# A change to a kernel

A Trainium2 kernel in Tile for eight cores. Each change is traced through the code before it is run; then its result is given, and at the end why.

## The inputs

From the reference program:

~~~python
D_MODEL = 1024
BATCH = 1
SEQ = 512
DEPTH = 1
CTX_LEN = 256
GRID_W = 64
CHUNK = 128
ROWS_PER_CHUNK = CHUNK // GRID_W
EPS = 1e-6
SSD_HEAD_DIM = 64
SSD_HEADS = D_MODEL // SSD_HEAD_DIM
SSD_WIDTH = SSD_HEADS * SSD_HEAD_DIM
SSD_GROUPS = 4
SSD_STATE = 128
SSD_CONV = 3
DT_MIN = 0.001
DT_MAX = 0.1
GN = SSD_GROUPS * SSD_STATE
N_XBC = SSD_WIDTH + 2 * GN
N_SCAN = N_XBC + 2 * SSD_HEADS
MLP_WIDTH = D_MODEL
MLP_GROUP_DIM = 128
MLP_GROUPS = MLP_WIDTH // MLP_GROUP_DIM
N_IN = N_SCAN + SSD_WIDTH + 2 * MLP_WIDTH + 2 * D_MODEL
N_EXPERTS = 16
EXPERT_FF = D_MODEL
CAPACITY_FACTOR = 2
kernel_name = 'hybrid_ssd_gmlp_ecmoe_dit_prefix'
_first_inputs = setup_float32
_narrow_inputs = setup_float32
~~~

## The kernel

This version passes the check below. Parts that the changes do not touch are left out, as marked.

~~~python
from concourse import mybir
import concourse.bass as bass
from concourse.libnrt import PhysicalAddress, get_dma_mask_from_physical, logical_to_physical_core_id
from concourse.masks import make_identity
BF = mybir.dt.bfloat16
F32 = mybir.dt.float32
I32 = mybir.dt.int32
ACT = mybir.ActivationFunctionType
ALU = mybir.AluOpType
G8 = [list(range(8))]
CORES = ("core_a", "core_b", "hbm")
EPS = 1e-6
def input_shard_spec():
    return {
        "w_s": (None, CORES, None, None),
        "b_s": (None, CORES, None),
        "sgu_ln_w": (None, CORES),
        "sgu_ln_b": (None, CORES),
        "dt_bias": (None, None, CORES),
        "a_log": (None, None, CORES),
        "d_skip": (None, CORES),
        "w_gate": (None, CORES, None, None),
# ... lines 23 to 25 left out
def kernel(tc, ins, outs):
    nc = tc.nc
    V, S, T, GP, SY = nc.vector, nc.scalar, nc.tensor, nc.gpsimd, nc.sync
# ... lines 29 to 31 left out
    with es:
        cp = es.enter_context(tc.sbuf_pool(name="cp", bufs=1))
        op = es.enter_context(tc.sbuf_pool(name="op", bufs=1))
        pp = es.enter_context(tc.psum_pool(name="pp", bufs=8))
        def sb(name, shape, dt=BF):
            return cp.tile(shape, dt, name=name)
        def ov(name, shape, dt, off):
            return op.tile(shape, dt, name=name, offset=off)
        lim = {"r0": [12288, 36864], "r0z": [0, 12288], "r2": [65536, 98304], "r1b": [36864, 65536], "r4": [98304, 114688], "r0b": [32768, 36864], "r5": [114688, 131072]}
        def rg_(name, shape, dt=BF, reg="r2"):
            n = 4 if dt in (F32, I32) else 2
            for d in shape[1:]:
                n *= d
            n = (n + 31) // 32 * 32
            o = lim[reg][0]
            lim[reg][0] += n
            assert lim[reg][0] <= lim[reg][1], (name, lim[reg])
            return op.tile(shape, dt, name=name, offset=o)
        def ps(name, dt=F32):
            return pp.tile([128, 512] if dt == F32 else [128, 1024], dt, name=name, tag="b")
        dep = mybir.DependencyInfo(mybir.DependencyClass.Sync, mybir.DependencyReason.DATA)
        queued = []
        def wload(dst, src, after=None, depth=4):
            i = SY.dma_start(out=dst, in_=src)
            if after is not None:
                tc.add_manual_dep(i.ins, after.ins.name, dep, reason="paced load")
            if len(queued) >= depth:
                tc.add_manual_dep(i.ins, queued[-depth].ins.name, dep, reason="paced load")
            queued.append(i)
            return i
        ET = mybir.EngineType
        es.enter_context(tc.manual_schedule(engines={ET.PE, ET.Activation, ET.DVE, ET.Pool, ET.SP}))
        def exchange(dst, src, pattern, kind="repeat"):
            with tc.collective(replica_groups=G8, shared_outs=[dst], sems=1) as cc:
                (recv,) = cc.sems
                inc = cc.remote_dma_broadcast_einops(dst, src, remote_sem=recv, **{kind: pattern})
                cc.wait_inc(recv, inc, acquire=[dst])
        def rsqrt(o, i, scale):
            S.activation(o, i, ACT.Ln, scale=scale, bias=epst[:])
            S.activation(o, o, ACT.Exp, scale=-0.5)
        crow = sb("crow", [24, 128])
        vrow = sb("vrow", [12, 128])
        vrow2 = sb("vrow2", [24, 128])
        S.dma_start(out=crow[0:8, :], in_=ins["c"][0, :].rearrange("(k p) -> k p", p=128))
        S.dma_start(out=crow[8:16, :], in_=ins["c_ctx"][:].rearrange("(k p) -> k p", p=128))
        S.dma_start(out=crow[16:24, :], in_=ins["norm1_w"][0, :].rearrange("(k p) -> k p", p=128))
# ... lines 78 to 93 left out
        lnw = rg_("lnw", [1, 128])
        lnb = rg_("lnb", [128, 128])
        wsr = rg_("wsr", [128, 128])
        bsr = rg_("bsr", [1, 128])
        SY.dma_start(out=wsr[:], in_=ins["w_s"][0, 0])
        SY.dma_start(out=lnb[:], in_=ins["sgu_ln_b"][0, :].partition_broadcast(128))
        ident = sb("ident", [128, 128])
        make_identity(nc, ident[:])
        onesb = sb("onesb", [128, 128])
# ... lines 103 to 105 left out
        mhalf = sb("mhalf", [128, 1], F32)
        V.memset(mhalf[:], -0.5)
        epst = sb("epst", [128, 1], F32)
        V.memset(epst[:], EPS)
        def warm(n, pw=None):
            pw = pw or ps("pw")
            for _ in range(n):
                T.matmul(pw[:].rearrange("p (c i) -> p c i", c=4), onesb[:], ident[:].unsqueeze(1).to_broadcast([128, 4, 128]), start=True, stop=True)
        tri = sb("tri", [128, 4, 128], F32)
        for q, (cm, st, base) in enumerate([(-1, 1, 0), (1, -1, 0), (1, -1, -1), (-1, 1, -1)]):
# ... lines 116 to 126 left out
        GP.dma_start(out=dtb[:], in_=ins["dt_bias"][0].partition_broadcast(128))
        alog = sb("alog", [128, 2, 2])
        GP.dma_start(out=alog[:], in_=ins["a_log"][0].partition_broadcast(128))
# ... lines 130 to 136 left out
        def xstat(c):
            src = xt[c][:] if c < 4 else ct[c - 4][:]
            if c % 2 == 0:
                S.activation(junk[:], src, ACT.Square, accum_out=ssx[:, c:c + 1])
            else:
                V.scalar_tensor_tensor(junk2[:], src, 1.0, src, op0=ALU.mult, op1=ALU.mult, accum_out=ssx[:, c:c + 1])
        def xrs(c0, n=2):
            rsqrt(rsx[:, c0:c0 + n], ssx[:, c0:c0 + n], 1.0 / 1024)
        def xnorm(c0, n=2):
            for c in range(c0, c0 + n):
                if c < 4:
                    V.tensor_scalar_mul(dxh[:, c, :], ident[:], rsx[:, c:c + 1])
                    V.scalar_tensor_tensor(dxl[:, c, :], ident[:], rsx[:, c:c + 1], dxh[:, c, :], op0=ALU.mult, op1=ALU.subtract)
                else:
                    V.tensor_scalar_mul(xr[:, c - 4, :], ct[c - 4][:], rsx[:, c:c + 1])
# ... lines 152 to 173 left out
        def xtrans(c, ks):
            for k in ks:
                for q in range(2):
                    T.matmul(pxl[k][:, c * 128:c * 128 + 128], xt[c][:, k * 128:k * 128 + 128], (dxh, dxl)[q][:, c, :], start=(q == 0), stop=(q == 1))
# ... lines 178 to 203 left out
        wgab = ov("wgab", [128, 8, 256], BF, 36864 + 5 * 2048)
# ... lines 205 to 207 left out
        WXS, WB, WC, WV, WU, WZ = range(6)
# ... lines 209 to 213 left out
        for q in (WC, WZ, WV):
            wload(win[q][:], winv[:, :, bass.ds(offs[q], 128)])
        SY.dma_start(out=adab[:, 256:768], in_=ins["ada_b"][0:1, bass.ds(pid * 512 + 2048, 512)])
        for q in range(4):
            wload(ada2[:, q * 2:q * 2 + 2, :], adav[:, q * 2:q * 2 + 2, bass.ds(pid * 512 + 2048, 512)])
        wload(win[WU][:], winv[:, :, bass.ds(offs[WU], 128)])
        for q in range(2):
            wload(wgab[:, q * 4:q * 4 + 4, :], winv[:, q * 4:q * 4 + 4, bass.ds(pid * 256 + 5152, 256)])
        xown = sb("xown", [64, 1024])
        rwb = sb("rwb", [128, 8, 16])
        SY.dma_start(out=xown[:], in_=ins["x"][0, bass.ds(pid * 64, 64), :])
        SY.dma_start(out=rwb[:], in_=ins["router_w"][0].rearrange("(k p) n -> p k n", p=128))
        wpb = ov("wpb", [128, 8, 1024], BF, 98304)
        wpa = ov("wpa", [128, 8, 1024], BF, 114688)
        wo = ov("wo", [128, 8, 1024], BF, 131072)
        wg, wu, wd = [None] * 2, [None] * 2, [None] * 2
        wg[0], wu[0] = sb("wg0", [128, 8, 1024]), sb("wu0", [128, 8, 1024])
        def bigload(t, src):
            v = src.rearrange("(k p) n -> p k n", p=128)
            for k in range(8):
                wload(t[:, k, :], v[:, k, :])
        bigload(wpb, ins["w_pb"][0])
        bigload(wpa, ins["w_pa"][0])
        bigload(wo, ins["w_o"][0])
        bigload(wg[0], ins["w_gate"][0, 0])
        bigload(wu[0], ins["w_up"][0, 0])
        xstat(4)
        xstat(5)
        xrs(4)
# ... lines 243 to 247 left out
        pl0 = ps("pl0")
        vT2 = sb("vT2", [128, 24], F32)
        n2, nws, nwf = vT2[:, 0:8], vT2[:, 8:16], vT2[:, 16:24]
        dcol = vT[:, 20:21]
        diag = rg_("diag", [128, 9, 128])
        s1 = sb("s1", [128, 2, 8], F32)
        for l in range(2):
            V.scalar_tensor_tensor(s1[:, l, :], modv[:, 8:16, l], 1.0, n1, op0=ALU.add, op1=ALU.mult)
        xmL = [ov(f"xmL{k}", [128, 512], BF, 53248 + k * 1024) for k in range(8)]
        xmC = [ov(f"xmC{k}", [128, 256], BF, 61440 + k * 512) for k in range(8)]
        def xs_mm(k):
            T.matmul(pl0[:], win[WXS][:, k, :], xmL[k][:], start=(k == 0), stop=(k == 7))
# ... lines 260 to 274 left out
        negm = sb("negm", [128, 2, 128])
# ... lines 276 to 291 left out
        GP.dma_start(out=vrow2[0:8, :], in_=ins["norm2_w"][0, :].rearrange("(k p) -> k p", p=128))
        GP.dma_start(out=vrow2[8:16, :], in_=ins["ssd_norm_w"][0, :].rearrange("(k p) -> k p", p=128))
        GP.dma_start(out=vrow2[16:24, :], in_=ins["final_norm_w"][:].rearrange("(k p) -> k p", p=128))
        GP.dma_start(out=lnw[:], in_=ins["sgu_ln_w"][0:1, :])
        GP.dma_start(out=bsr[:], in_=ins["b_s"][0, 0:1, :])
# ... lines 297 to 300 left out
        xnorm(4)
        def inproj(w, name):
            pl = ps(name)
            for k in range(8):
                T.matmul(pl[:], win[w][:, k, :], xmL[k][:], start=(k == 0), stop=(k == 7))
            return pl
        def conv_mm(q):
            pcv = ps(f"pcv{q}")
            for t in range(3):
                T.matmul(pcv[:], diag[:, q * 3 + t, :], pre[:, q, t:t + 512], start=(t == 0), stop=(t == 2))
            return pcv
# ... lines 312 to 314 left out
        pl = inproj(WB, "pl1")
# ... lines 316 to 330 left out
        pl = inproj(WC, "pl2")
# ... lines 332 to 362 left out
        dgd = rg_("dgd", [128, 128])
        V.tensor_scalar_mul(dgd[:], ident[:], dcol)
        for q in range(9):
            V.tensor_scalar_mul(diag[:, q, :], ident[:], vT[:, 8 + q:9 + q])
        pa = ps("pa")
        for q in range(2):
            dq = (dAh, dAl)[q][:].rearrange("p d c h -> p (d c h)")
            for m in range(4):
                d = m % 2
                T.matmul(pa[:, m * 12:m * 12 + 12], mask[:, m, :], dq[:, d * 12:d * 12 + 12], start=(q == 0 and m == 0), stop=(q == 1), skip_group_check=True)
            T.matmul(pa[:, 48:72], onesb[:], dq, start=False, stop=(q == 1), skip_group_check=True)
        nacum = sb("nacum", [128, 2, 6, 2], F32)
        V.tensor_scalar_mul(nacum[:].rearrange("p d c h -> p (d c h)"), pa[:, 0:24], -1.0)
        wst = sb("wst", [128, 2, 6, 2], F32)
        wstf = wst[:].rearrange("p d c h -> p (d c h)")
        S.activation(wstf, pa[:, 24:48], ACT.Exp)
        cd = sb("cd", [128, 2, 6, 2], F32)
        S.activation(cd[:].rearrange("p d c h -> p (d c h)"), pa[:, 48:72], ACT.Exp)
        V.tensor_mul(wstf, wstf, dtvf)
        E = rg_("E", [128, 2, 2, 4, 128], BF, "r0")
        L = rg_("L", [128, 2, 2, 4, 128], BF, "r0")
        pbc = {}
        for d in range(2):
            for h in range(2):
                pb_ = ps(f"pbc{d}{h}")
                pbc[d, h] = pb_
                for c in range(4):
                    T.matmul(pb_[:, c * 128:c * 128 + 128], dAh[:, d, 2 + c, h:h + 1].to_broadcast([128, 128]), mask[:, d, :], start=(c == 0), stop=False, skip_group_check=True)
                    T.matmul(pb_[:, c * 128:c * 128 + 128], dAl[:, d, 2 + c, h:h + 1].to_broadcast([128, 128]), mask[:, d, :], start=False, stop=True, skip_group_check=True)
                S.activation(E[:, d, h].rearrange("p c i -> p (c i)"), pb_[:], ACT.Exp)
        pcv = [conv_mm(0), conv_mm(1)]
        for d in range(2):
            for h in range(2):
                pb_ = pbc[d, h]
                T.matmul(pb_[:].rearrange("p (c i) -> p c i", c=4), ident[:], negm[:, d:d + 1, :].to_broadcast([128, 4, 128]), start=False, stop=True, skip_group_check=True)
        for d in range(2):
            for h in range(2):
                pb_ = pbc[d, h]
                for c in range(4):
                    S.activation(L[:, d, h, c, :], pb_[:, c * 128:c * 128 + 128], ACT.Exp, bias=nacum[:, d, 2 + c, h:h + 1])
        pcv.append(conv_mm(2))
        S.preload_act_table_set("silu_and_others")
        for q in (2, 0, 1):
            S.activation(xbc[:, q, :], pcv[q][:], ACT.Silu, bias=vT[:, 17 + q:18 + q])
        pcc = ps("pcc")
        for q in range(2):
            for t in range(3):
                T.matmul(pcc[:, q * 256:q * 256 + 256], diag[:, q * 3 + t, :], prc[:, q, t:t + 256], start=(t == 0 and q == 0), stop=(t == 2), skip_group_check=True)
        for q in range(2):
            S.activation(xbcc[:, q, :], pcc[:, q * 256:q * 256 + 256], ACT.Silu, bias=vT[:, 17 + q:18 + q])
        pz = inproj(WZ, "pz")
        zs = rg_("zs", [128, 512])
        S.activation(zs[:], pz[:], ACT.Silu)
        S.preload_act_table_set("gelu_apprx_tanh_and_others")
        CT, BT, xsT = xbc[:, 2, :], xbc[:, 1, :], xbc[:, 0, :]
        pm2 = ps("pm2")
# ... lines 419 to 431 left out
        for c in range(4):
            for k in range(8):
                T.matmul(pvv[:, c * 128:c * 128 + 128], xmL[k][:, c * 128:c * 128 + 128], win[WV][:, k, :], start=(k == 0), stop=(k == 7))
        pcb = ps("pcb")
        for c in range(4):
            T.matmul(pcb[:, c * 128:c * 128 + 128], BT[:, c * 128:c * 128 + 128], CT[:, c * 128:c * 128 + 128], start=True, stop=True)
        pxt = ps("pxt", BF)
        pbt = ps("pbt", BF)
        for q, pq in [(0, pxt), (1, pbt)]:
            for c in range(6):
                src = xbcc[:, q, c * 128:c * 128 + 128] if c < 2 else xbc[:, q, (c - 2) * 128:(c - 2) * 128 + 128]
                T.transpose(pq[:, c * 128:c * 128 + 128], src, ident[:])
        Gm = rg_("Gm", [128, 2, 2, 4, 128], BF, "r0z")
        CE = rg_("CE", [128, 2, 2, 512], BF, "r0z")
        for d in range(2):
            for h in range(2):
                V.tensor_tensor(CE[:, d, h], E[:, d, h].rearrange("p c i -> p (c i)"), CT, ALU.mult)
        xtok = rg_("xtok", [128, 6, 2, 64], BF, "r0")
        V.tensor_copy(xtok[:].rearrange("p c h f -> p (c h f)"), pxt[:, 0:768])
        Btok = rg_("Btok", [128, 6, 128], BF, "r0")
        V.tensor_copy(Btok[:].rearrange("p c n -> p (c n)"), pbt[:, 0:768])
        cb = rg_("cb", [128, 4, 128], BF, "r0")
        xst = rg_("xst", [128, 2, 6, 2, 64], BF, "r0")
        xdt = rg_("xdt", [128, 2, 4, 2, 64], BF, "r0")
        for d in range(2):
            V.tensor_tensor(xst[:, d], xtok[:], wst[:, d].unsqueeze(3).to_broadcast([128, 6, 2, 64]), ALU.mult)
            GP.tensor_tensor(xdt[:, d], xtok[:, 2:6], dtv[:, d, 2:6].unsqueeze(3).to_broadcast([128, 4, 2, 64]), ALU.mult)
        V.tensor_copy(cb[:].rearrange("p c i -> p (c i)"), pcb[:])
        for d in range(2):
            for h in range(2):
                V.tensor_tensor(Gm[:, d, h], L[:, d, h], cb[:], ALU.mult)
        vtk = rg_("vtk", [128, 4, 128], F32)
        vst = sb("vst", [128, 8], F32)
        for c in range(4):
            S.activation(vtk[:, c, :], pvv[:, c * 128:c * 128 + 128], ACT.Gelu_apprx_tanh, accum_out=vst[:, c:c + 1])
        for c in range(4):
            S.activation(junk[:, c * 128:c * 128 + 128], vtk[:, c, :], ACT.Square, accum_out=vst[:, 4 + c:5 + c])
        pu = inproj(WU, "pu")
        vsa = sb("vsa", [128, 8, 8], F32)
        exchange(vsa[:], vst[:], "R p f -> S p R f")
        ptw = ps("ptw", BF)
        T.transpose(ptw[:, 0:128], wsr[:], ident[:])
        T.transpose(ptw[:, 128:129], lnw[:], ident[0:1, 0:1])
        wsT = rg_("wsT", [128, 128])
        S.copy(wsT[:], ptw[:, 0:128])
        lnwT = sb("lnwT", [128, 1], F32)
        V.tensor_copy(lnwT[:], ptw[:, 128:129])
        pS = []
        for gq in range(3):
            pS_ = ps(f"pS{gq}")
            pS.append(pS_)
            for c2 in range(2):
                c = gq * 2 + c2
                for d in range(2):
                    T.matmul(pS_[:, c2 * 256 + d * 128:c2 * 256 + d * 128 + 128], Btok[:, c, :],
                             xst[:, d, c].rearrange("p h f -> p (h f)"), start=True, stop=True)
        def Sv(c, d, h):
            o = (c % 2) * 256 + d * 128 + h * 64
            return pS[c // 2][:, o:o + 64]
        hst = rg_("hst", [128, 2, 5, 128], F32, "r0")
        hbf = rg_("hbf", [128, 2, 4, 128], BF, "r0z")
        seqs = [[0, 1, 2, 3, 4], [1, 0, 5, 4, 3]]
        for d in range(2):
            V.tensor_copy(hst[:, d, 0, :], pS[0][:, seqs[d][0] * 256 + d * 128:seqs[d][0] * 256 + d * 128 + 128])
        uT = rg_("uT", [128, 512], F32)
        S.activation(uT[:], pu[:], ACT.Gelu_apprx_tanh)
        pbm = ps("pbm")
        T.matmul(pbm[:, 0:128], lnb[:], wsT[:], start=True, stop=False)
        T.matmul(pbm[:, 0:128], onesb[0:1, :], bsr[:], start=False, stop=True)
        pv2 = ps("pv2", BF)
        T.transpose(pv2[:, 0:24], vrow2[0:24, :], ident[0:24, 0:24])
        V.tensor_copy(vT2[:], pv2[:, 0:24])
        sgu = rg_("sgu", [128, 512])
        payg = rg_("payg", [128, 8, 2, 64])
        def gate_in(b):
            pl = ps(f"pgate{b}")
            for k in range(8):
                T.matmul(pl[:], wgab[:, k, b * 128:b * 128 + 128], xmL[k][:], start=(k == 0), stop=(k == 7))
            S.activation(payg[:, :, b, :], pl[:].rearrange("p (s t) -> p s t", s=8), ACT.Tanh, scale=0.5)
        for st in range(1, 5):
            for d in range(2):
                c = seqs[d][st]
                for h in range(2):
                    V.scalar_tensor_tensor(hst[:, d, st, h * 64:h * 64 + 64], hst[:, d, st - 1, h * 64:h * 64 + 64],
                                           cd[:, d, c, h:h + 1], Sv(c, d, h), op0=ALU.mult, op1=ALU.add)
                lc = (st - 1) if d == 0 else 4 - st
                GP.tensor_copy(hbf[:, d, lc, :], hst[:, d, st, :])
        gate_in(0)
        bmx = rg_("bmx", [128, 128], F32)
        S.copy(bmx[:], pbm[:, 0:128])
        gate_in(1)
        S.preload_act_table_set("natural_log_exp_and_others")
        vsr = sb("vsr", [128, 8], F32)
        V.tensor_reduce(out=vsr[:], in_=vsa[:].rearrange("p r f -> p f r"), op=ALU.add, axis=mybir.AxisListType.X)
        V.tensor_scalar_mul(vsr[:], vsr[:], 1.0 / 1024)
        vmu2 = sb("vmu2", [128, 4], F32)
        V.tensor_mul(vmu2[:], vsr[:, 0:4], vsr[:, 0:4])
        V.tensor_sub(vmu2[:], vsr[:, 4:8], vmu2[:])
        vrs = sb("vrs", [128, 4], F32)
        V.tensor_scalar(vmu2[:], vmu2[:], 0.0, EPS, op0=ALU.max, op1=ALU.add)
        GP.tensor_tensor(vrs[:], vmu2[:], mhalf[:, 0:1].to_broadcast([128, 4]), ALU.pow)
        py = ps("py")
        T.matmul(py[:], dgd[:], xsT, start=True, stop=False, skip_group_check=True)
        for c in range(4):
            for h in range(2):
                o = py[h * 64:h * 64 + 64, c * 128:c * 128 + 128]
                for d in range(2):
                    T.matmul(o, xdt[:, d, c, h, :], Gm[:, d, h, c, :], start=False, stop=False, skip_group_check=True)
                for d in range(2):
                    T.matmul(o, hbf[:, d, c, h * 64:h * 64 + 64], CE[:, d, h, c * 128:c * 128 + 128], start=False, stop=(d == 1), skip_group_check=True)
        g = rg_("g", [128, 512])
        V.tensor_mul(g[:], py[:], zs[:])
        vn = rg_("vn", [128, 4, 128])
        for c in range(4):
            V.tensor_scalar(vn[:, c, :], vtk[:, c, :], vsr[:, c:c + 1], vrs[:, c:c + 1], op0=ALU.subtract, op1=ALU.mult)
        pmx = ps("pmx")
        for c in range(4):
            T.matmul(pmx[:, c * 128:c * 128 + 128], vn[:, c, :], wsT[:], start=True, stop=True)
        mxl = rg_("mxl", [128, 512], F32)
        V.scalar_tensor_tensor(mxl[:].rearrange("p (c i) -> p c i", c=4), pmx[:].rearrange("p (c i) -> p c i", c=4), lnwT[:], bmx[:].unsqueeze(1).to_broadcast([128, 4, 128]), op0=ALU.mult, op1=ALU.add)
        V.tensor_mul(sgu[:], mxl[:], uT[:])
        s2 = sb("s2", [128, 8], F32)
        V.scalar_tensor_tensor(s2[:], sc2, 1.0, n2, op0=ALU.add, op1=ALU.mult)
        g1h = sb("g1h", [128, 8], F32)
        V.tensor_scalar_mul(g1h[:], g1, 0.5)
        pxo = ps("pxo", BF)
        for k in range(8):
            T.transpose(pxo[:, k * 64:k * 64 + 64], xown[:, k * 128:k * 128 + 128], ident[0:64, 0:64])
        xoT = sb("xoT", [128, 8, 64])
        S.copy(xoT[:].rearrange("p k t -> p (k t)"), pxo[:, 0:512])
        rsgu = sb("rsgu", [128, 8, 64])
        rgab = sb("rgab", [128, 8, 128])
        rg = sb("rg", [128, 8, 64])
        gab = rgab[:].rearrange("p r (b t) -> p (r b) t", b=2)
        with tc.collective(replica_groups=G8, shared_outs=[rg[:], rgab[:], rsgu[:]], sems=3) as cc:
            pat = "R p (S t) -> S p R t"
            inc = [cc.remote_dma_broadcast_einops(rg[:], g[:], remote_sem=cc.sems[0], rearrange=pat),
                   cc.remote_dma_broadcast_einops(rgab[:], payg[:].rearrange("p s b t -> p s (b t)"), remote_sem=cc.sems[1], rearrange="R p S f -> S p R f"),
                   cc.remote_dma_broadcast_einops(rsgu[:], sgu[:], remote_sem=cc.sems[2], rearrange=pat)]
            for i, rt in enumerate([rg, rgab, rsgu]):
                cc.wait_inc(cc.sems[i], inc[i], acquire=[rt[:]])
        warm(3)
        gsq = cp.tile([128, 8, 64], BF, name="gsq", tag="tsq", bufs=1)
        S.activation(gsq[:], rg[:], ACT.Square)
        gw = sb("gw", [128, 8, 64])
        V.tensor_tensor(gw[:], rg[:], nws.unsqueeze(2).to_broadcast([128, 8, 64]), ALU.mult)
        pgs = ps("pgs")
        for q in range(4):
            for k2 in range(2):
                T.matmul(pgs[:, q * 64:q * 64 + 64], onesb[:], gsq[:, q * 2 + k2, :], start=(k2 == 0), stop=(k2 == 1))
        warm(4)
        grs = sb("grs", [128, 256], F32)
        S.activation(grs[:], pgs[:, 0:256], ACT.Ln, scale=1.0 / 256, bias=epst[:])
        S.activation(grs[:], grs[:], ACT.Exp, scale=-0.5)
        gn = sb("gn", [128, 8, 64])
        V.tensor_tensor(gn[:].rearrange("p (q k) t -> p q k t", q=4), gw[:].rearrange("p (q k) t -> p q k t", q=4),
                        grs[:].rearrange("p (q t) -> p q t", q=4).unsqueeze(2).to_broadcast([128, 4, 2, 64]), ALU.mult)
        def proj(w, r, name):
            pq = [ps(f"{name}{half}") for half in range(2)]
            for kh in range(2):
                for half in range(2):
                    for k in range(kh * 4, kh * 4 + 4):
                        for b in range(4):
                            T.matmul(pq[half][:, b * 64:b * 64 + 64], w[:, k, (half * 4 + b) * 128:(half * 4 + b) * 128 + 128], r[:, k, :],
                                     start=(k == 0 and b == 0), stop=(k == 7), skip_group_check=True)
            return pq
        def hv(t, half):
            return t[:, half * 4:half * 4 + 4, :].rearrange("p k t -> p (k t)")
        t1 = cp.tile([128, 8, 64], F32, name="t1", tag="tf", bufs=2)
        t2 = cp.tile([128, 8, 64], F32, name="t2", tag="tf", bufs=2)
        mrg = sb("mrg", [128, 8, 64])
        pp_ = proj(wpa, gn, "ppa")
        for hf in range(2):
            pq = pp_[hf]
            V.scalar_tensor_tensor(hv(t1, hf), hv(gab, hf), 1.0, pq[:, 0:256], op0=ALU.add, op1=ALU.mult)
        rwf = sb("rwf", [128, 8, 16], F32)
        V.tensor_copy(rwf[:], rwb[:])
        rwp = sb("rwp", [128, 8, 16], F32)
        V.tensor_tensor(rwp[:], rwf[:], s2[:].unsqueeze(2).to_broadcast([128, 8, 16]), ALU.mult)
        rws = sb("rws", [128, 8, 16], F32)
        V.tensor_tensor(rws[:], rwf[:], sh2.unsqueeze(2).to_broadcast([128, 8, 16]), ALU.mult)
        rwr = sb("rwr", [128, 16], F32)
        V.tensor_reduce(out=rwr[:], in_=rws[:].rearrange("p k e -> p e k"), op=ALU.add, axis=mybir.AxisListType.X)
        sh2b = sb("sh2b", [128, 8])
        V.tensor_copy(sh2b[:], sh2)
        identf = sb("identf", [64, 64], F32)
        V.tensor_copy(identf[:], ident[0:64, 0:64])
        pp_ = proj(wpb, rsgu[:], "ppb")
        for hf in range(2):
            pq = pp_[hf]
            V.scalar_tensor_tensor(hv(t2, hf), hv(gab, 2 + hf), 1.0, pq[:, 0:256], op0=ALU.add, op1=ALU.mult)
            V.tensor_add(hv(mrg, hf), hv(t1, hf), hv(t2, hf))
        psh = ps("psh")
        T.matmul(psh[:, 0:16], onesf[:], rwr[:], start=True, stop=True)
        shb = sb("shb", [64, 16], F32)
        V.tensor_copy(shb[:], psh[0:64, 0:16])
        psr = ps("psr")
        for k in range(8):
            dh = k // 4
            T.matmul(psr[dh * 64:dh * 64 + 64, (k % 4) * 128:(k % 4) * 128 + 128], sh2b[:, k:k + 1].to_broadcast([128, 64]), ident[:], start=True, stop=True)
        sh2r = sb("sh2r", [128, 512])
        S.copy(sh2r[:], psr[:])
        hT = sb("hT", [128, 8, 64], F32)
        hs_ = sb("hs_", [128, 8, 64])
        hsq = cp.tile([128, 8, 64], BF, name="hsq", tag="tsq", bufs=1)
        pp_ = proj(wo, mrg, "ppo")
        for hf in range(2):
            pq = pp_[hf]
            hs = slice(hf * 4, hf * 4 + 4)
            for b in range(4):
# ... lines 642 to 644 left out
        for hf in range(2):
            hs = slice(hf * 4, hf * 4 + 4)
            V.tensor_tensor(hs_[:, hs, :], hT[:, hs, :], s2[:, hs].unsqueeze(2).to_broadcast([128, 4, 64]), ALU.mult)
        plg = ps("plg")
        for k in range(8):
            T.matmul(plg[0:64, 0:16], hT[:, k, :], rwp[:, k, :], start=(k == 0), stop=(k == 7))
        pht = ps("pht")
        for k in range(8):
            for hf in range(2):
                T.matmul(pht[hf * 64:hf * 64 + 64, 0:1], hsq[:, k, :], onesb[:, 0:1], start=(k == 0), stop=(k == 7), skip_group_check=True)
        hrt = sb("hrt", [128, 1], F32)
        rsqrt(hrt[:], pht[:, 0:1], 1.0 / 1024)
        lg = sb("lg", [64, 16], F32)
        V.scalar_tensor_tensor(lg[:], plg[0:64, 0:16], hrt[0:64], shb[:], op0=ALU.mult, op1=ALU.add)
        nmx = sb("nmx", [64, 1], F32)
        V.tensor_reduce(out=nmx[:], in_=lg[:], op=ALU.max, axis=mybir.AxisListType.X, negate=True)
        aff = sb("aff", [64, 16], F32)
        asum = sb("asum", [64, 1], F32)
        S.activation(aff[:], lg[:], ACT.Exp, bias=nmx[:], accum_out=asum[:])
        V.reciprocal(asum[:], asum[:])
        V.tensor_scalar_mul(aff[:], aff[:], asum[:])
        affr = sb("affr", [64, 8, 2], F32)
        xfo = sb("xfo", [128, 512])
        xfall = rg_("xfall", [128, 8, 512], BF, reg="r1b")
        pxf = ps("pxf")
        for k in range(8):
            dh = k // 4
            T.matmul(pxf[dh * 64:dh * 64 + 64, (k % 4) * 128:(k % 4) * 128 + 128], hs_[:, k, :], ident[:], start=True, stop=True)
        V.scalar_tensor_tensor(xfo[:], pxf[:], hrt[:], sh2r[:], op0=ALU.mult, op1=ALU.add)
        with tc.collective(replica_groups=G8, shared_outs=[affr[:], xfall[:]], sems=2) as cc:
            q0, q1 = cc.sems
            i0 = cc.remote_dma_broadcast_einops(affr[:], aff[:], remote_sem=q0, rearrange="R p (S f) -> S p R f")
            cc.wait_inc(q0, i0, acquire=[affr[:]])
            i1 = cc.remote_dma_broadcast_einops(xfall[:], xfo[:], remote_sem=q1, repeat="R p f -> S p R f")
            cc.wait_inc(q1, i1, acquire=[xfall[:]])
        wd = [ov(f"wd{e}", [128, 8, 1024], BF, e * 16384) for e in range(2)]
        wg[1] = ov("wg1", [128, 8, 1024], BF, 65536)
        wu[1] = ov("wu1", [128, 8, 1024], BF, 81920)
        for t, n, e in [(wd[0], "w_down", 0), (wg[1], "w_gate", 1), (wu[1], "w_up", 1)]:
            bigload(t, ins[n][0, e])
        wd1v = ins["w_down"][0, 1].rearrange("(k p) n -> p k n", p=128)
        for hf in range(2):
            for k in range(0, 8, 2):
                wload(wd[1][:, k:k + 2, hf * 512:hf * 512 + 512], wd1v[:, k:k + 2, hf * 512:hf * 512 + 512])
        warm(11)
        key = sb("key", [64, 8, 2], F32)
        ki = key[:].rearrange("p r e -> p (r e)").bitcast(I32)
        V.tensor_single_scalar(ki, affr[:].rearrange("p r e -> p (r e)").bitcast(I32), -512, op=ALU.bitwise_and)
# ... lines 693 to 698 left out
        Pg = rg_("Pg", [64, 8, 128], BF, reg="r0b")
        junk3 = ov("junk3", [128, 2048], BF, 49152)
        junk3b = ov("junk3b", [128, 2048], BF, 53248)
        dg = rg_("dg", [64, 2, 8, 64], F32, reg="r1b")
        pbk = [ps("pbk0"), ps("pbk0b"), ps("pbk1")]
        for q in range(3):
            for rh in range(2):
                if q != 1:
                    V.tensor_tensor(dg[:, q // 2, rh * 4:rh * 4 + 4], identf[:].unsqueeze(1).to_broadcast([64, 4, 64]),
                                    key[:, rh * 4:rh * 4 + 4, q // 2:q // 2 + 1].to_broadcast([64, 4, 64]), ALU.mult)
                T.matmul(pbk[q][:, rh * 256:rh * 256 + 256], onesf[0:64, :], dg[:, q // 2, rh * 4:rh * 4 + 4].rearrange("p r t -> p (r t)"), start=True, stop=True)
# ... lines 710 to 713 left out
        warm(4)
        def by_act(e, c, src):
            S.activation(junk3b[:, (c % 4) * 512:(c % 4) * 512 + 512], src[:], ACT.Sign, bias=ksn[:, c, e:e + 1], accum_out=rank[:, e, c:c + 1])
        def slots(e, c0):
            V.tensor_scalar(rank[:, e, c0:4], rank[:, e, c0:4], 511.0, 0.5, op0=ALU.add, op1=ALU.mult)
            for hf in range(2):
                for src in range(2):
                    V.tensor_copy(rka[hf * 64:hf * 64 + 64, e, src * 4:src * 4 + 4], rank[src * 64:src * 64 + 64, e, :])
            V.tensor_tensor(Pm[:, e], iot[:].unsqueeze(1).to_broadcast([128, 8, 64]), rka[:, e].unsqueeze(2).to_broadcast([128, 8, 64]), ALU.is_equal)
# ... lines 723 to 731 left out
        def gather(e):
            pxg = [ps(f"pxg{e}{dh}") for dh in range(2)]
            for b in range(4):
                for r in range(8):
                    for dh in range(2):
                        T.matmul(pxg[dh][:, b * 64:b * 64 + 64], xfall[dh * 64:dh * 64 + 64, r, b * 128:b * 128 + 128],
                                 Pm[dh * 64:dh * 64 + 64, e, r, :], start=(r == 0), stop=(r == 7))
            xg[e] = rg_(f"xg{e}", [128, 8, 64], BF, reg="r4")
            V.tensor_copy(hv(xg[e], 0), pxg[0][:, 0:256])
            S.copy(hv(xg[e], 1), pxg[1][:, 0:256])
        sg = [rg_(f"sg{e}", [128, 8, 64], BF, reg="r4") for e in range(2)]
        def gate(e):
            pp_ = proj(wg[e], xg[e], f"pgt{e}")
            for hf in range(2):
                S.activation(hv(sg[e], hf), pp_[hf][:, 0:256], ACT.Silu)
        def up(e):
            hid[e] = rg_(f"hid{e}", [128, 8, 64], BF, reg="r4")
            pp_ = proj(wu[e], xg[e], f"pup{e}")
            for hf in range(2):
                V.tensor_mul(hv(hid[e], hf), pp_[hf][:, 0:256], hv(sg[e], hf))
# ... lines 752 to 755 left out
        def y_evac(e, hf, p):
            V.tensor_tensor(yT[:, hf * 4:hf * 4 + 4, e * 64:e * 64 + 64], p[:, 0:256].rearrange("p (k t) -> p k t", k=4),
                            g2[:, hf * 4:hf * 4 + 4].unsqueeze(2).to_broadcast([128, 4, 64]), ALU.mult)
        def down_part(p, hf, k0):
            for k in range(k0, k0 + 4):
                for b in range(4):
                    T.matmul(p[:, b * 64:b * 64 + 64], wd[1][:, k, (hf * 4 + b) * 128:(hf * 4 + b) * 128 + 128], hid[1][:, k, :],
                             start=(k == 0 and b == 0), stop=(k == 7), skip_group_check=True)
        def turn(hf):
            pty = ps(f"pty{hf}", BF)
            for b in range(4):
                T.transpose(pty[:, b * 128:b * 128 + 128], yT[:, hf * 4 + b, :], ident[:])
            V.tensor_copy(ysb[hf][:], pty[:, 0:512])
# ... lines 769 to 779 left out
        for hf in range(2):
# ... lines 781 to 789 left out
        h2s = cp.tile([128, 8, 64], BF, name="h2s", tag="tsq", bufs=1)
        def scatter(b):
            psc = ps(f"psc{b}")
            T.matmul(psc[:], ysb[b // 4][:, (b % 4) * 128:(b % 4) * 128 + 128], PgT[:], start=True, stop=True)
            o = part[b // 2][:, :, b % 2, :]
            if b in (0, 1, 2, 4, 6):
                S.copy(o, psc[:].rearrange("p (s t) -> p s t", s=8))
            else:
                V.tensor_copy(o, psc[:].rearrange("p (s t) -> p s t", s=8))
# ... lines 799 to 812 left out
        with tc.collective(replica_groups=G8, shared_outs=[t[:] for t in rcv], sems=4) as cc:
            inc = [cc.remote_dma_broadcast_einops(rcv[q][:], part[q][:].rearrange("p s b t -> p s (b t)"), remote_sem=cc.sems[q], rearrange="R p S f -> S p R f") for q in range(4)]
            for q in range(4):
                cc.wait_inc(cc.sems[q], inc[q], acquire=[rcv[q][:]])
        def qv(t, q):
            return t[:, q * 2:q * 2 + 2, :].rearrange("p k t -> p (k t)")
# ... lines 819 to 839 left out
        def route(arm, r):
            first = arm.logical - arm.logical % 8
            src, dst = (logical_to_physical_core_id(first + q, arm.node_id_4, trn_type="TRN2") for q in (r, 0))
            pa = PhysicalAddress.from_phys(dst)
            return pa.rid, pa.pnc, get_dma_mask_from_physical(src, dst)
        with tc.collective(replica_groups=G8, shared_outs=[t[:] for t in fall], sems=2) as cc:
            for arm in tc.SwitchCoreId([ET.Pool, ET.SP, ET.Activation]):
# ... lines 847 to 851 left out
                else:
                    cc.wait_entry_barrier(synchronizes=[t[:] for t in fall])
                    total = sum(route(arm, q)[2].bit_count() for q in range(1, 8))
                    for q in range(2):
                        cc.wait_inc(cc.sems[q], total, acquire=[fall[q][:]])
                    for q in range(2):
                        for dh in range(2):
# ... lines 859 to 865 left out
~~~

## The check

Each version is built for the chip and then run in the instruction-level simulator with its race detector on. The run must end, and the outputs must be finite and agree with the reference within bounds. A version can fail by a data race, a semaphore race, a deadlock, NaN or inf, wrong values, a read of memory that it has not written, or a refusal by the build. The simulator fills memory that was never written with NaN and refuses most reads of bytes that still belong to an earlier tile. Tile gives a tile its slot at its first write; tiles of one tag take their slots in the order in which the code first writes them, while other ready work may be reordered; a deadlock over slots is found when the kernel is built.

## Change 1, to the kernel above

~~~diff
--- before.py
+++ after.py
@@ -228,15 +228,14 @@
         wo = ov("wo", [128, 8, 1024], BF, 131072)
         wg, wu, wd = [None] * 2, [None] * 2, [None] * 2
         wg[0], wu[0] = sb("wg0", [128, 8, 1024]), sb("wu0", [128, 8, 1024])
-        def bigload(t, src):
+        def bigload(t, src, after=None, first=0):
             v = src.rearrange("(k p) n -> p k n", p=128)
             for k in range(8):
-                wload(t[:, k, :], v[:, k, :])
+                wload(t[:, k, :], v[:, k, :], after=after if k == first else None)
         bigload(wpb, ins["w_pb"][0])
         bigload(wpa, ins["w_pa"][0])
         bigload(wo, ins["w_o"][0])
         bigload(wg[0], ins["w_gate"][0, 0])
-        bigload(wu[0], ins["w_up"][0, 0])
         xstat(4)
         xstat(5)
         xrs(4)
@@ -379,6 +378,14 @@
         cd = sb("cd", [128, 2, 6, 2], F32)
         S.activation(cd[:].rearrange("p d c h -> p (d c h)"), pa[:, 48:72], ACT.Exp)
         V.tensor_mul(wstf, wstf, dtvf)
+        nah = sb("nah", [128, 2, 6, 2])
+        nal = sb("nal", [128, 2, 6, 2])
+        V.tensor_copy(nah[:], nacum[:])
+        V.tensor_sub(nal[:], nacum[:], nah[:])
+        nmh = ov("nmh", [128, 2, 2, 4, 128], BF, 0)
+        for d in range(2):
+            for h in range(2):
+                V.tensor_tensor(nmh[:, d, h], negm[:, d:d + 1, :].to_broadcast([128, 4, 128]), nah[:, d, 2:6, h:h + 1].to_broadcast([128, 4, 128]), ALU.add)
         E = rg_("E", [128, 2, 2, 4, 128], BF, "r0")
         L = rg_("L", [128, 2, 2, 4, 128], BF, "r0")
         pbc = {}
@@ -394,12 +401,12 @@
         for d in range(2):
             for h in range(2):
                 pb_ = pbc[d, h]
-                T.matmul(pb_[:].rearrange("p (c i) -> p c i", c=4), ident[:], negm[:, d:d + 1, :].to_broadcast([128, 4, 128]), start=False, stop=True, skip_group_check=True)
+                T.matmul(pb_[:], ident[:], nmh[:, d, h].rearrange("p c i -> p (c i)"), start=False, stop=False, skip_group_check=True)
+                T.matmul(pb_[:].rearrange("p (c i) -> p c i", c=4), ident[:], nal[:, d, 2:6, h:h + 1].to_broadcast([128, 4, 128]), start=False, stop=True, skip_group_check=True)
         for d in range(2):
             for h in range(2):
                 pb_ = pbc[d, h]
-                for c in range(4):
-                    S.activation(L[:, d, h, c, :], pb_[:, c * 128:c * 128 + 128], ACT.Exp, bias=nacum[:, d, 2 + c, h:h + 1])
+                S.activation(L[:, d, h].rearrange("p c i -> p (c i)"), pb_[:], ACT.Exp)
         pcv.append(conv_mm(2))
         S.preload_act_table_set("silu_and_others")
         for q in (2, 0, 1):
@@ -447,35 +454,28 @@
             for h in range(2):
                 V.tensor_tensor(CE[:, d, h], E[:, d, h].rearrange("p c i -> p (c i)"), CT, ALU.mult)
         xtok = rg_("xtok", [128, 6, 2, 64], BF, "r0")
-        V.tensor_copy(xtok[:].rearrange("p c h f -> p (c h f)"), pxt[:, 0:768])
         Btok = rg_("Btok", [128, 6, 128], BF, "r0")
-        V.tensor_copy(Btok[:].rearrange("p c n -> p (c n)"), pbt[:, 0:768])
         cb = rg_("cb", [128, 4, 128], BF, "r0")
         xst = rg_("xst", [128, 2, 6, 2, 64], BF, "r0")
         xdt = rg_("xdt", [128, 2, 4, 2, 64], BF, "r0")
+        V.tensor_copy(cb[:].rearrange("p c i -> p (c i)"), pcb[:])
+        V.tensor_copy(xtok[:].rearrange("p c h f -> p (c h f)"), pxt[:, 0:768])
+        V.tensor_copy(Btok[:].rearrange("p c n -> p (c n)"), pbt[:, 0:768])
+        for h in range(2):
+            GP.tensor_tensor(Gm[:, 0, h], L[:, 0, h], cb[:], ALU.mult)
         for d in range(2):
             V.tensor_tensor(xst[:, d], xtok[:], wst[:, d].unsqueeze(3).to_broadcast([128, 6, 2, 64]), ALU.mult)
             GP.tensor_tensor(xdt[:, d], xtok[:, 2:6], dtv[:, d, 2:6].unsqueeze(3).to_broadcast([128, 4, 2, 64]), ALU.mult)
-        V.tensor_copy(cb[:].rearrange("p c i -> p (c i)"), pcb[:])
-        for d in range(2):
-            for h in range(2):
-                V.tensor_tensor(Gm[:, d, h], L[:, d, h], cb[:], ALU.mult)
+        for h in range(2):
+            V.tensor_tensor(Gm[:, 1, h], L[:, 1, h], cb[:], ALU.mult)
         vtk = rg_("vtk", [128, 4, 128], F32)
         vst = sb("vst", [128, 8], F32)
         for c in range(4):
             S.activation(vtk[:, c, :], pvv[:, c * 128:c * 128 + 128], ACT.Gelu_apprx_tanh, accum_out=vst[:, c:c + 1])
         for c in range(4):
             S.activation(junk[:, c * 128:c * 128 + 128], vtk[:, c, :], ACT.Square, accum_out=vst[:, 4 + c:5 + c])
-        pu = inproj(WU, "pu")
         vsa = sb("vsa", [128, 8, 8], F32)
         exchange(vsa[:], vst[:], "R p f -> S p R f")
-        ptw = ps("ptw", BF)
-        T.transpose(ptw[:, 0:128], wsr[:], ident[:])
-        T.transpose(ptw[:, 128:129], lnw[:], ident[0:1, 0:1])
-        wsT = rg_("wsT", [128, 128])
-        S.copy(wsT[:], ptw[:, 0:128])
-        lnwT = sb("lnwT", [128, 1], F32)
-        V.tensor_copy(lnwT[:], ptw[:, 128:129])
         pS = []
         for gq in range(3):
             pS_ = ps(f"pS{gq}")
@@ -488,26 +488,30 @@
         def Sv(c, d, h):
             o = (c % 2) * 256 + d * 128 + h * 64
             return pS[c // 2][:, o:o + 64]
+        pu = inproj(WU, "pu")
+        uT = rg_("uT", [128, 512], F32)
+        S.activation(uT[:], pu[:], ACT.Gelu_apprx_tanh)
+        S.preload_act_table_set("natural_log_exp_and_others")
+        ptw = ps("ptw", BF)
+        T.transpose(ptw[:, 0:128], wsr[:], ident[:])
+        T.transpose(ptw[:, 128:129], lnw[:], ident[0:1, 0:1])
+        wsT = rg_("wsT", [128, 128])
+        S.copy(wsT[:], ptw[:, 0:128])
+        lnwT = sb("lnwT", [128, 1], F32)
+        S.copy(lnwT[:], ptw[:, 128:129])
+        pbm = ps("pbm")
+        T.matmul(pbm[:, 0:128], lnb[:], wsT[:], start=True, stop=False)
+        T.matmul(pbm[:, 0:128], onesb[0:1, :], bsr[:], start=False, stop=True)
+        bmx = rg_("bmx", [128, 128], F32)
+        S.copy(bmx[:], pbm[:, 0:128])
+        pv2 = ps("pv2", BF)
+        T.transpose(pv2[:, 0:24], vrow2[0:24, :], ident[0:24, 0:24])
+        S.copy(vT2[:], pv2[:, 0:24])
         hst = rg_("hst", [128, 2, 5, 128], F32, "r0")
         hbf = rg_("hbf", [128, 2, 4, 128], BF, "r0z")
         seqs = [[0, 1, 2, 3, 4], [1, 0, 5, 4, 3]]
         for d in range(2):
             V.tensor_copy(hst[:, d, 0, :], pS[0][:, seqs[d][0] * 256 + d * 128:seqs[d][0] * 256 + d * 128 + 128])
-        uT = rg_("uT", [128, 512], F32)
-        S.activation(uT[:], pu[:], ACT.Gelu_apprx_tanh)
-        pbm = ps("pbm")
-        T.matmul(pbm[:, 0:128], lnb[:], wsT[:], start=True, stop=False)
-        T.matmul(pbm[:, 0:128], onesb[0:1, :], bsr[:], start=False, stop=True)
-        pv2 = ps("pv2", BF)
-        T.transpose(pv2[:, 0:24], vrow2[0:24, :], ident[0:24, 0:24])
-        V.tensor_copy(vT2[:], pv2[:, 0:24])
-        sgu = rg_("sgu", [128, 512])
-        payg = rg_("payg", [128, 8, 2, 64])
-        def gate_in(b):
-            pl = ps(f"pgate{b}")
-            for k in range(8):
-                T.matmul(pl[:], wgab[:, k, b * 128:b * 128 + 128], xmL[k][:], start=(k == 0), stop=(k == 7))
-            S.activation(payg[:, :, b, :], pl[:].rearrange("p (s t) -> p s t", s=8), ACT.Tanh, scale=0.5)
         for st in range(1, 5):
             for d in range(2):
                 c = seqs[d][st]
@@ -515,12 +519,7 @@
                     V.scalar_tensor_tensor(hst[:, d, st, h * 64:h * 64 + 64], hst[:, d, st - 1, h * 64:h * 64 + 64],
                                            cd[:, d, c, h:h + 1], Sv(c, d, h), op0=ALU.mult, op1=ALU.add)
                 lc = (st - 1) if d == 0 else 4 - st
-                GP.tensor_copy(hbf[:, d, lc, :], hst[:, d, st, :])
-        gate_in(0)
-        bmx = rg_("bmx", [128, 128], F32)
-        S.copy(bmx[:], pbm[:, 0:128])
-        gate_in(1)
-        S.preload_act_table_set("natural_log_exp_and_others")
+                (GP.tensor_copy if st < 4 else S.copy)(hbf[:, d, lc, :], hst[:, d, st, :])
         vsr = sb("vsr", [128, 8], F32)
         V.tensor_reduce(out=vsr[:], in_=vsa[:].rearrange("p r f -> p f r"), op=ALU.add, axis=mybir.AxisListType.X)
         V.tensor_scalar_mul(vsr[:], vsr[:], 1.0 / 1024)
@@ -529,7 +528,8 @@
         V.tensor_sub(vmu2[:], vsr[:, 4:8], vmu2[:])
         vrs = sb("vrs", [128, 4], F32)
         V.tensor_scalar(vmu2[:], vmu2[:], 0.0, EPS, op0=ALU.max, op1=ALU.add)
-        GP.tensor_tensor(vrs[:], vmu2[:], mhalf[:, 0:1].to_broadcast([128, 4]), ALU.pow)
+        S.activation(vrs[:], vmu2[:], ACT.Ln)
+        S.activation(vrs[:], vrs[:], ACT.Exp, scale=-0.5)
         py = ps("py")
         T.matmul(py[:], dgd[:], xsT, start=True, stop=False, skip_group_check=True)
         for c in range(4):
@@ -537,55 +537,64 @@
                 o = py[h * 64:h * 64 + 64, c * 128:c * 128 + 128]
                 for d in range(2):
                     T.matmul(o, xdt[:, d, c, h, :], Gm[:, d, h, c, :], start=False, stop=False, skip_group_check=True)
+        for c in (1, 2, 0, 3):
+            for h in range(2):
+                o = py[h * 64:h * 64 + 64, c * 128:c * 128 + 128]
                 for d in range(2):
                     T.matmul(o, hbf[:, d, c, h * 64:h * 64 + 64], CE[:, d, h, c * 128:c * 128 + 128], start=False, stop=(d == 1), skip_group_check=True)
         g = rg_("g", [128, 512])
-        V.tensor_mul(g[:], py[:], zs[:])
+        g_i = V.tensor_mul(g[:], py[:], zs[:])
         vn = rg_("vn", [128, 4, 128])
         for c in range(4):
             V.tensor_scalar(vn[:, c, :], vtk[:, c, :], vsr[:, c:c + 1], vrs[:, c:c + 1], op0=ALU.subtract, op1=ALU.mult)
-        pmx = ps("pmx")
-        for c in range(4):
-            T.matmul(pmx[:, c * 128:c * 128 + 128], vn[:, c, :], wsT[:], start=True, stop=True)
-        mxl = rg_("mxl", [128, 512], F32)
-        V.scalar_tensor_tensor(mxl[:].rearrange("p (c i) -> p c i", c=4), pmx[:].rearrange("p (c i) -> p c i", c=4), lnwT[:], bmx[:].unsqueeze(1).to_broadcast([128, 4, 128]), op0=ALU.mult, op1=ALU.add)
-        V.tensor_mul(sgu[:], mxl[:], uT[:])
+        sgu = rg_("sgu", [128, 512])
+        payg = rg_("payg", [128, 8, 2, 64])
+        def gate_in(b):
+            pl = ps(f"pgate{b}")
+            for k in range(8):
+                T.matmul(pl[:], wgab[:, k, b * 128:b * 128 + 128], xmL[k][:], start=(k == 0), stop=(k == 7))
+            S.copy(payg[:, :, b, :], pl[:].rearrange("p (s t) -> p s t", s=8))
+        rsgu = sb("rsgu", [128, 8, 64])
+        rgab = sb("rgab", [128, 8, 128])
+        rg = sb("rg", [128, 8, 64])
+        gab = rgab[:].rearrange("p r (b t) -> p (r b) t", b=2)
+        bigload(wu[0], ins["w_up"][0, 0], after=g_i)
+        with tc.collective(replica_groups=G8, shared_outs=[rg[:], rgab[:], rsgu[:]], sems=3) as cc:
+            pat = "R p (S t) -> S p R t"
+            inc = cc.remote_dma_broadcast_einops(rg[:], g[:], remote_sem=cc.sems[0], rearrange=pat)
+            cc.wait_inc(cc.sems[0], inc, acquire=[rg[:]])
+            gate_in(0)
+            pmx = ps("pmx")
+            for c in range(4):
+                T.matmul(pmx[:, c * 128:c * 128 + 128], vn[:, c, :], wsT[:], start=True, stop=True)
+            mxl = rg_("mxl", [128, 512], F32)
+            V.scalar_tensor_tensor(mxl[:].rearrange("p (c i) -> p c i", c=4), pmx[:].rearrange("p (c i) -> p c i", c=4), lnwT[:], bmx[:].unsqueeze(1).to_broadcast([128, 4, 128]), op0=ALU.mult, op1=ALU.add)
+            V.tensor_mul(sgu[:], mxl[:], uT[:])
+            inc = cc.remote_dma_broadcast_einops(rsgu[:], sgu[:], remote_sem=cc.sems[2], rearrange=pat)
+            cc.wait_inc(cc.sems[2], inc, acquire=[rsgu[:]])
+            gsq = cp.tile([128, 8, 64], BF, name="gsq", tag="tsq", bufs=1)
+            S.activation(gsq[:], rg[:], ACT.Square)
+            gw = sb("gw", [128, 8, 64])
+            V.tensor_tensor(gw[:], rg[:], nws.unsqueeze(2).to_broadcast([128, 8, 64]), ALU.mult)
+            pgs = ps("pgs")
+            for q in range(4):
+                for k2 in range(2):
+                    T.matmul(pgs[:, q * 64:q * 64 + 64], onesb[:], gsq[:, q * 2 + k2, :], start=(k2 == 0), stop=(k2 == 1))
+            grs = sb("grs", [128, 256], F32)
+            S.activation(grs[:], pgs[:, 0:256], ACT.Ln, scale=1.0 / 256, bias=epst[:])
+            S.activation(grs[:], grs[:], ACT.Exp, scale=-0.5)
+            S.preload_act_table_set("exp_and_others")
+            gate_in(1)
+            inc = cc.remote_dma_broadcast_einops(rgab[:], payg[:].rearrange("p s b t -> p s (b t)"), remote_sem=cc.sems[1], rearrange="R p S f -> S p R f")
+            cc.wait_inc(cc.sems[1], inc, acquire=[rgab[:]])
+        gn = sb("gn", [128, 8, 64])
+        for hf in range(2):
+            V.tensor_tensor(gn[:, hf * 4:hf * 4 + 4].rearrange("p (q k) t -> p q k t", q=2), gw[:, hf * 4:hf * 4 + 4].rearrange("p (q k) t -> p q k t", q=2),
+                            grs[:, hf * 128:hf * 128 + 128].rearrange("p (q t) -> p q t", q=2).unsqueeze(2).to_broadcast([128, 2, 2, 64]), ALU.mult)
         s2 = sb("s2", [128, 8], F32)
         V.scalar_tensor_tensor(s2[:], sc2, 1.0, n2, op0=ALU.add, op1=ALU.mult)
         g1h = sb("g1h", [128, 8], F32)
         V.tensor_scalar_mul(g1h[:], g1, 0.5)
-        pxo = ps("pxo", BF)
-        for k in range(8):
-            T.transpose(pxo[:, k * 64:k * 64 + 64], xown[:, k * 128:k * 128 + 128], ident[0:64, 0:64])
-        xoT = sb("xoT", [128, 8, 64])
-        S.copy(xoT[:].rearrange("p k t -> p (k t)"), pxo[:, 0:512])
-        rsgu = sb("rsgu", [128, 8, 64])
-        rgab = sb("rgab", [128, 8, 128])
-        rg = sb("rg", [128, 8, 64])
-        gab = rgab[:].rearrange("p r (b t) -> p (r b) t", b=2)
-        with tc.collective(replica_groups=G8, shared_outs=[rg[:], rgab[:], rsgu[:]], sems=3) as cc:
-            pat = "R p (S t) -> S p R t"
-            inc = [cc.remote_dma_broadcast_einops(rg[:], g[:], remote_sem=cc.sems[0], rearrange=pat),
-                   cc.remote_dma_broadcast_einops(rgab[:], payg[:].rearrange("p s b t -> p s (b t)"), remote_sem=cc.sems[1], rearrange="R p S f -> S p R f"),
-                   cc.remote_dma_broadcast_einops(rsgu[:], sgu[:], remote_sem=cc.sems[2], rearrange=pat)]
-            for i, rt in enumerate([rg, rgab, rsgu]):
-                cc.wait_inc(cc.sems[i], inc[i], acquire=[rt[:]])
-        warm(3)
-        gsq = cp.tile([128, 8, 64], BF, name="gsq", tag="tsq", bufs=1)
-        S.activation(gsq[:], rg[:], ACT.Square)
-        gw = sb("gw", [128, 8, 64])
-        V.tensor_tensor(gw[:], rg[:], nws.unsqueeze(2).to_broadcast([128, 8, 64]), ALU.mult)
-        pgs = ps("pgs")
-        for q in range(4):
-            for k2 in range(2):
-                T.matmul(pgs[:, q * 64:q * 64 + 64], onesb[:], gsq[:, q * 2 + k2, :], start=(k2 == 0), stop=(k2 == 1))
-        warm(4)
-        grs = sb("grs", [128, 256], F32)
-        S.activation(grs[:], pgs[:, 0:256], ACT.Ln, scale=1.0 / 256, bias=epst[:])
-        S.activation(grs[:], grs[:], ACT.Exp, scale=-0.5)
-        gn = sb("gn", [128, 8, 64])
-        V.tensor_tensor(gn[:].rearrange("p (q k) t -> p q k t", q=4), gw[:].rearrange("p (q k) t -> p q k t", q=4),
-                        grs[:].rearrange("p (q t) -> p q t", q=4).unsqueeze(2).to_broadcast([128, 4, 2, 64]), ALU.mult)
         def proj(w, r, name):
             pq = [ps(f"{name}{half}") for half in range(2)]
             for kh in range(2):
@@ -600,10 +609,14 @@
         t1 = cp.tile([128, 8, 64], F32, name="t1", tag="tf", bufs=2)
         t2 = cp.tile([128, 8, 64], F32, name="t2", tag="tf", bufs=2)
         mrg = sb("mrg", [128, 8, 64])
+        gt = gab
+        for hf in range(2):
+            S.activation(gt[:, hf * 8:hf * 8 + 8], gab[:, hf * 8:hf * 8 + 8], ACT.Tanh, scale=0.5)
+        S.preload_act_table_set("natural_log_exp_and_others")
         pp_ = proj(wpa, gn, "ppa")
         for hf in range(2):
             pq = pp_[hf]
-            V.scalar_tensor_tensor(hv(t1, hf), hv(gab, hf), 1.0, pq[:, 0:256], op0=ALU.add, op1=ALU.mult)
+            V.scalar_tensor_tensor(hv(t1, hf), hv(gt, hf), 1.0, pq[:, 0:256], op0=ALU.add, op1=ALU.mult)
         rwf = sb("rwf", [128, 8, 16], F32)
         V.tensor_copy(rwf[:], rwb[:])
         rwp = sb("rwp", [128, 8, 16], F32)
@@ -619,8 +632,13 @@
         pp_ = proj(wpb, rsgu[:], "ppb")
         for hf in range(2):
             pq = pp_[hf]
-            V.scalar_tensor_tensor(hv(t2, hf), hv(gab, 2 + hf), 1.0, pq[:, 0:256], op0=ALU.add, op1=ALU.mult)
+            V.scalar_tensor_tensor(hv(t2, hf), hv(gt, 2 + hf), 1.0, pq[:, 0:256], op0=ALU.add, op1=ALU.mult)
             V.tensor_add(hv(mrg, hf), hv(t1, hf), hv(t2, hf))
+        pxo = ps("pxo", BF)
+        for k in range(8):
+            T.transpose(pxo[:, k * 64:k * 64 + 64], xown[:, k * 128:k * 128 + 128], ident[0:64, 0:64])
+        xoT = sb("xoT", [128, 8, 64])
+        S.copy(xoT[:].rearrange("p k t -> p (k t)"), pxo[:, 0:512])
         psh = ps("psh")
         T.matmul(psh[:, 0:16], onesf[:], rwr[:], start=True, stop=True)
         shb = sb("shb", [64, 16], F32)
@@ -662,7 +680,7 @@
         asum = sb("asum", [64, 1], F32)
         S.activation(aff[:], lg[:], ACT.Exp, bias=nmx[:], accum_out=asum[:])
         V.reciprocal(asum[:], asum[:])
-        V.tensor_scalar_mul(aff[:], aff[:], asum[:])
+        aff_i = V.tensor_scalar_mul(aff[:], aff[:], asum[:])
         affr = sb("affr", [64, 8, 2], F32)
         xfo = sb("xfo", [128, 512])
         xfall = rg_("xfall", [128, 8, 512], BF, reg="r1b")
@@ -681,12 +699,12 @@
         wg[1] = ov("wg1", [128, 8, 1024], BF, 65536)
         wu[1] = ov("wu1", [128, 8, 1024], BF, 81920)
         for t, n, e in [(wd[0], "w_down", 0), (wg[1], "w_gate", 1), (wu[1], "w_up", 1)]:
-            bigload(t, ins[n][0, e])
+            bigload(t, ins[n][0, e], after=aff_i if t is wg[1] else None, first=2)
         wd1v = ins["w_down"][0, 1].rearrange("(k p) n -> p k n", p=128)
         for hf in range(2):
             for k in range(0, 8, 2):
                 wload(wd[1][:, k:k + 2, hf * 512:hf * 512 + 512], wd1v[:, k:k + 2, hf * 512:hf * 512 + 512])
-        warm(11)
+        warm(13)
         key = sb("key", [64, 8, 2], F32)
         ki = key[:].rearrange("p r e -> p (r e)").bitcast(I32)
         V.tensor_single_scalar(ki, affr[:].rearrange("p r e -> p (r e)").bitcast(I32), -512, op=ALU.bitwise_and)
~~~

### Trace

1. Hunks in order.
 - `bigload` gains `after`/`first`; the `wu[0]` load leaves its early place.
 - New `nah`, `nal` ([128,2,6,2] BF, cp pool) and `nmh` (op pool, offset 0).
 - The mask matmul into each `pbc` bank becomes two; four biased Exps become one.
 - `cb`, `xtok`, `Btok` copies are reordered; `Gm[:, 0]` goes to GP, `Gm[:, 1]` stays on V.
 - `pu`, `ptw` move behind `pS`, and `pbm`, `pv2` move ahead of `hst`; their small copies go to S. `hbf` at st=4 goes to S. The `pow` becomes Ln and Exp.
 - `py` is split into two passes, and `g_i` is named.
 - One three-send collective becomes staged sends on sems 0, 2, 1 with compute between. `payg` is sent raw; tanh is applied in place on `rgab` after receipt.
 - `gn` goes by halves, `pxo` moves, `aff_i` paces `wg[1]`, and warm counts change.

2. Bytes of `nmh`: 2·2·4·128 = 2048 elements, 4096 bytes, so [0,4096). In `r0z`, `Gm` takes 4096 bytes, `CE` 4096, `hbf` 2048. If nothing unseen took `r0z` first, `Gm` is [0,4096), `CE` [4096,8192), `hbf` [8192,10240). Does `Gm` overwrite `nmh` too soon? The last readers of `nmh` are the PE matmuls into `pbc`; `L` needs those banks, and `Gm` reads `L`. `Gm`'s first write also waits for `nmh`'s release. `E` starts at 12288, clear of it.

3. Could an earlier tenant of [0,4096) still be needed after `nmh` is written? The placements of `xt`, `ct`, `ada2`, `pre` are left out. `r0z` is 12288 bytes, which equals six 2048-byte rows of x and context. `pre` and `ada2` are read after `nmh`, but no printed line puts them at 0. Nothing printed shows a conflict, and nothing more can be said.

4. Algebra of `L`. Before: exp(pbc + negm + nacum[j]) with j the partition. Now `ident` as stationary gives out[m,n] = rhs[m,n], so PSUM gains `nmh[j,c,i]` = negm + nah, then `nal[j,c]`. Operand shapes: `negm[:, d:d+1, :]` broadcasts to [128,4,128]; `nah[:, d, 2:6, h:h+1]` is [128,4,1] broadcast to the same; the output is [128,4,128]. The index 2:6 equals the old `2 + c`. Where negm is 0 the bf16 sum is exactly `nah`, and `nal` restores the remainder. In masked cells rounding is relative to a large negative number, and the exponential stays near zero.

5. Bits in `pbc`: c=0's first matmul has `start=(c == 0)`, clearing the bank's bits; c=1..3 overwrite where clear, then `dAl` adds. By then all 512 columns have their bits set, so both new full-width matmuls add, as the Trainium skill states for a matmul without `first_mm`. `E` reads each bank before the PE changes it: a write after a read on one tile, which Tile orders.

6. Is each moved operand legal? `GP.tensor_tensor(Gm[:, 0, h], L, cb)` has SBUF operands only. `cb` is now copied from `pcb` before it. `S.copy(lnwT, ptw)` and `S.copy(vT2, pv2)` read bf16 PSUM and write SBUF fp32; the skill allows ScalarE reads of any dtype at element alignment. `S.copy(hbf, hst)` is SBUF to SBUF. All legal.

7. PSUM slots, tag "b", 8 buffers, counted in program order. At `pS0..2`: `pvv`, `pcb`, `pxt`, `pbt` already have their last readers traced. Then 3 live plus `pu` (read by `uT` at once), `ptw` (two copies), `pbm` (bmx), `pv2` (vT2): never above 4 of those. After the state chain `pS` is free; `py` is read by `g_i`. In the collective: `pgate0`, `pmx`, `pgs`, `pgate1`, each evacuated before the next is opened. The users of `pm2` are partly left out, but there is ample room. Does an engine cycle arise? PE `pbm` waits for S `wsT`, which waits for PE `ptw` and S `uT`, which waits for PE `pu`; every edge goes backwards in program order.

8. `py`: the first matmul starts the bank with `dgd`; then 16 `xdt` products; then c in (1,2,0,3), h, d: 16 `hbf` products, none with start. `hbf` at st=4 is lc=3 for d=0 and lc=0 for d=1, written by S; st=1..3 by GP. Chunks 1 and 2 come first, then 0 and 3, and all four are covered. The sum keeps the same terms.

9. `vrs`: `vmu2` is max(var,0)+EPS, so Ln sees a positive value; Exp with scale −0.5 gives the inverse root. `natural_log_exp_and_others` was preloaded after `uT`'s Gelu, the last Gelu. No zero or negative input arises.

10. Staged collective. Sends: `g` on sem 0, wait; `sgu` on sem 2, wait; `payg` on sem 1, wait. Can one wait be satisfied by another's increments? Three distinct semaphores, one send from each core on each. A fast peer's `sgu` lands on sem 2 while this core waits on sem 0. All three destinations are in `shared_outs` from entry. Does a send depend on a peer's later stage? `sgu` needs own `vn`, `wsT`, `mxl`; `payg` needs own `wgab`, `xmL`. Each core's stage n send precedes its stage n+1 work, so no ring of waits forms. Compute within the block uses `rg` only after `acquire=[rg[:]]`.

11. In-place tanh: `gt = gab`, range hf*8..+8 of 16 blocks, after the wait acquiring `rgab`. Each peer writes `rgab` once, so no later remote write meets it. `hv(gt, hf)` takes blocks 0–3 and 4–7; `hv(gt, 2 + hf)` takes 8–15; index r·2+b gives core r's block b, as before. Tables: `exp_and_others` is preloaded before `gate_in(1)` and contains tanh; Copy is in every set. Numbers: the pre-activation is rounded to bf16 once more, about 2⁻⁹ relative, which the half-scaled tanh damps. Routing could in principle flip on a near tie, but `payg` was already bf16.

12. `gn` halves: gw blocks 4·hf..+4 as (q=2,k=2); grs columns hf·128..+128 as (q=2,t=64), broadcast to [128,2,2,64]. Groups 0,1 then 2,3 match `pgs` columns q·64.

13. SP queue. `wu[0]`, k=0, waits on `g_i`, already traced and independent of those loads; later loads follow the depth-4 chain. `wg[1]`, k=2, waits on `aff_i`, traced before it; k=0,1 wait only for slots. `wu[0]`'s first reader is `up(0)`, far later. No backward wait.

14. Region `r2`: the same tiles of the same sizes in a new order, so the assert's final sum is unchanged. Growth of cp is 48+48 bytes plus padding; the total cannot be formed. `wg[1]`/`wu[1]` over `r2` wait for those tiles' releases, including the `sgu` and `payg` sends. `xoT` is still written before the `ppo` evacuation. The removed `warm(3)` and `warm(4)` feed no reader.

15. Weighing: no fault follows from the printed lines. The riskiest new access is `nmh` at offset 0, whose earlier tenant is unseen; its later side is closed by `Gm` reading `L`, which reads the banks `nmh` fed. Second is the in-place tanh on a shared output, closed by `cc.wait_inc(cc.sems[1], inc, acquire=[rgab[:]])`. The forecast is a pass, with leftover doubt over the unseen layout and compute inside the collective block.

Verdict before the run: it passes the check (chance of passing: 80 in 100).

### Result

The version passed the check.

## Why change 1 passed

A near version deadlocked:

~~~text
concourse.bass_interp.DeadlockException: Deadlock detected!
Tile nmh_622 (needed by I-623, InstTensorTensor from kernel.py::388) is waiting for a slot of tag 'offset=131072 bytes=4096 bufs=1 align_bytes=32' of pool 'op' (bufs=1); live tiles on the bytes of that tag's free slots: wo_329.
If tiles on the same bytes must be live at the same time, give one of them other bytes, for example with offset= or a larger ring window.
Core 0, ins I-624, InstTensorTensor from kernel.py::388 deadlocked waiting for instruction I-623, InstTensorTensor from kernel.py::388 to start in instruction I-624
[cut]
~~~

From that version to this one:

~~~diff
--- before.py
+++ after.py
@@ -383,5 +383,5 @@
         V.tensor_copy(nah[:], nacum[:])
         V.tensor_sub(nal[:], nacum[:], nah[:])
-        nmh = ov("nmh", [128, 2, 2, 4, 128], BF, 131072)
+        nmh = ov("nmh", [128, 2, 2, 4, 128], BF, 0)
         for d in range(2):
             for h in range(2):
~~~

The easiest place to break is the placement of the new tile `nmh`: 2·2·4·128 bf16 elements, 4096 bytes. This version has `nmh = ov("nmh", [128, 2, 2, 4, 128], BF, 0)`, so bytes [0,4096).

The near version put it at 131072, where `wo = ov("wo", [128, 8, 1024], BF, 131072)` holds 16384 bytes, [131072,147456). The message names that pair: `nmh_622`, needed by I-623, waits for a slot while `wo_329` is live on those bytes. `wo` is read last by `proj(wo, mrg, "ppo")`. That lies after the `nmh` additions, and its data descend from the `L` they feed, so `wo` could not be released first. The message supplies the deciding rule: tiles live at the same time need different bytes.

At offset 0 no live tile blocked the write for good, as the pass shows; whether the write had to wait for an earlier tile there cannot be read from the printed lines. On the later side `Gm`, likely from byte 0 of `r0z` too, follows safely. The `pbc` matmuls read `nmh`, the Exp into `L` reads those banks, and `Gm` multiplies `L`. Tile gives `Gm` its slot only after `nmh` is released.

In `pbc` the added matmuls have `start=False` after all 512 columns were written, so they accumulate; that is the Trainium skill's PSUM rule.

On a chip. No chip run of this version is shown, and a pass in the simulator leaves that open.

The trace in hindsight. The forecast was right. Step 3 asked the deciding question, whether an earlier tile on those bytes is still needed, and had to leave it open; step 2 closed only the later side, and step 5 the accumulation.

Step 13 is false in "k=0,1 wait only for slots": `wload` also adds a dependency on `queued[-depth]`, so with depth 4 those two wait for the `wd[0]` loads of k=4 and k=5. Step 10's "while this core waits on sem 0" misleads: `cc.wait_inc` itself holds no engine here; later accesses of `rg` wait.

Step 3's "`pre` and `ada2` are read after `nmh`" rests on left-out lines for `ada2`, and step 13's first reader of `wu[0]` on the unseen call of `up(0)`. The pass settles for the simulator the doubts over the unseen tenant at offset 0, the cp space and the compute inside the collective.

To carry over. When a new tile is given a fixed offset, list the tiles written earlier whose bytes it covers and check that each one's last use can come before the new tile's first write and does not depend on it; a preloaded weight such as `wo` stays live until its projection.
